# A change to a kernel

A Trainium2 kernel in Tile for eight cores. Each change is traced through the code before it is run; then its result is given, and at the end why.

## The inputs

From the reference program:

~~~python
D_MODEL = 1024
BATCH = 1
SEQ = 256
DEPTH = 1
D_MIX = D_MODEL
MOBA_HEADS = 8
MOBA_HEAD_DIM = 64
MOBA_WIDTH = MOBA_HEADS * MOBA_HEAD_DIM
MOBA_BLOCK = 256
MOBA_TOPK = 3
MOBA_QCHUNK = 128
ROPE_THETA = 500000.0
ROPE_DIM = MOBA_HEAD_DIM // 4
DN_HEADS = 4
DN_KEY_DIM = 128
DN_VAL_DIM = 128
DN_QK_WIDTH = DN_HEADS * DN_KEY_DIM
DN_WIDTH = DN_HEADS * DN_VAL_DIM
DN_CONV = 4
DN_CONV_CH = 2 * DN_QK_WIDTH + DN_WIDTH
DN_CHUNK = 64
IN_SPLITS = (MOBA_WIDTH, MOBA_WIDTH, MOBA_WIDTH, MOBA_WIDTH,
             DN_QK_WIDTH, DN_QK_WIDTH, DN_WIDTH, DN_WIDTH, DN_HEADS, DN_HEADS)
D_IN = sum(IN_SPLITS)
NORM_EPS = 1e-6
NEG_INF = -1e30
kernel_name = "hymba_moba_gated_deltanet_layer"
_drawn_inputs = setup_float32
def setup_float32(seed: int = 0) -> dict:
    key = jax.random.key(0)
    ks = jax.random.split(key, 12)
    f32 = jnp.float32
    nrm = lambda k_, shape: jax.random.normal(k_, shape, f32)
    x = nrm(ks[0], (BATCH, SEQ, D_MODEL))
    c = nrm(ks[1], (BATCH, D_MODEL))
    ada_w = nrm(ks[2], (DEPTH, D_MODEL, 3 * D_MODEL)) * (0.5 * D_MODEL ** -0.5)
    ada_b = 0.01 * nrm(ks[3], (DEPTH, 3 * D_MODEL))
    pre_norm_w = 1.0 + 0.02 * nrm(ks[4], (DEPTH, D_MODEL))
    post_norm_w = 1.0 + 0.02 * nrm(ks[5], (DEPTH, D_MODEL))
    w_in = nrm(ks[6], (DEPTH, D_MODEL, D_IN)) * D_MODEL ** -0.5
    conv_w = nrm(ks[7], (DEPTH, DN_CONV, DN_CONV_CH)) * DN_CONV ** -0.5
    a_log = jnp.log(jax.random.uniform(ks[8], (DEPTH, DN_HEADS), f32, 1.0, 16.0))
    dt = jnp.exp(jax.random.uniform(ks[9], (DEPTH, DN_HEADS), f32, math.log(0.001), math.log(0.1)))
    dt_bias = dt + jnp.log(-jnp.expm1(-dt))
    dn_norm_w = 1.0 + 0.02 * nrm(ks[10], (DEPTH, DN_VAL_DIM))
    w_out = nrm(ks[11], (DEPTH, D_MIX, D_MODEL)) * D_MIX ** -0.5
    return {"x": x, "c": c, "ada_w": ada_w, "ada_b": ada_b, "pre_norm_w": pre_norm_w,
            "post_norm_w": post_norm_w, "w_in": w_in, "conv_w": conv_w, "a_log": a_log,
            "dt_bias": dt_bias, "dn_norm_w": dn_norm_w, "w_out": w_out}
def setup_float32(seed=0):
    import zlib
    import numpy as np
    out = dict(_drawn_inputs(seed))
    spreads = {}
    factors = {'ada_b': 4.716, 'pre_norm_w': 6.122, 'post_norm_w': 22.603, 'dn_norm_w': 27.97}
    for name, (base, spread) in spreads.items():
        noise = np.random.default_rng([zlib.crc32(name.encode()), seed]).standard_normal(out[name].shape)
        drawn = base * np.exp(spread * noise) if base else spread * noise
        out[name] = __import__('jax').numpy.asarray(drawn.astype(out[name].dtype))
    for name, factor in factors.items():
        out[name] = (out[name] * factor).astype(out[name].dtype)
    return out
def setup_inputs():
    return {k: jnp.asarray(v).astype(jnp.bfloat16) for k, v in setup_float32(0).items()}
~~~

## The kernel

This version passes the check below. Lines that stand in the diff are not repeated here, as marked.

~~~python
import numpy as np
import ml_dtypes
import concourse.bass as bass
from concourse import mybir
BF = mybir.dt.bfloat16
F32 = mybir.dt.float32
ACT = mybir.ActivationFunctionType
OP = mybir.AluOpType
AX = mybir.AxisListType
GROUPS = [list(range(8))]
NEG = -1e30
def input_shard_spec():
    eight = ("core_a", "core_b", "hbm")
    return {"c": (None, eight), "ada_w": (None, eight, None)}
def _consts():
    i = np.arange(128)
# ... lines 17 to 27 stand in the diff
    m_caus = np.where(r >= c, 0.0, NEG)
    i16 = ((i[:, None] % 16) == np.arange(16)[None, :]).astype(np.float64)
    perm = np.zeros((128, 128))
    for base in (0, 64):
        for a in range(8):
            perm[base + a + 8, base + a] = 1.0
            perm[base + a, base + a + 8] = 1.0
    blk = ((r % 32) == (c % 32)).astype(np.float64)
    t = np.arange(256, dtype=np.float64)
    inv = np.power(500000.0, -np.arange(0, 16, 2, dtype=np.float64) / 16.0)
    ang = t[None, :] * inv[:, None]
    cos = np.ones((128, 256))
    sin = np.zeros((128, 256))
    for base in (0, 64):
        cos[base : base + 8] = np.cos(ang)
# ... lines 43 to 49 stand in the diff
def kernel(tc, ins, outs):
    nc = tc.nc
    out = outs[0]
    ci, ca, cbm = _consts()
    ci_d = nc.inline_tensor(ci, name="ci")
    ca_d = nc.inline_tensor(ca, name="ca")
    cb_d = nc.inline_tensor(cbm, name="cbm")
    PE, DVE, SC, GP = nc.tensor, nc.vector, nc.scalar, nc.gpsimd
    ld = nc.sync.dma_start
    with tc.sbuf_pool(name="sb", bufs=1) as sb, tc.psum_pool(name="ps", bufs=1) as psp, tc.manual_schedule():
        bk = [psp.tile([128, 512], F32, name=f"bank{i}") for i in range(8)]
        def st(shape, dt=BF, name=None):
            return sb.tile(list(shape), dt, name=name)
        def mm(o, l, r, a=True, z=True, **kw):
            PE.matmul(o, lhsT=l, rhs=r, start=a, stop=z, **kw)
        def coll(out_t):
            h = tc.collective(replica_groups=GROUPS, shared_outs=[out_t], sems=1)
            return h, h.__enter__()
        ada = st([128, 3072], name="ada")
        ld(out=ada[:, 0:1024], in_=ins["ada_w"][0, :, 0:1024])
        c_sb = st([128, 1], name="c_sb")
        SC.dma_start(out=c_sb[:], in_=ins["c"][0, :].rearrange("(p o) -> p o", o=1))
        ld(out=ada[:, 1024:2048], in_=ins["ada_w"][0, :, 1024:2048])
        SC.preload_act_table_set("natural_log_exp_and_others")
        x_sb = st([128, 2, 1024], name="x_sb")
        xr = ins["x"][0, :, :].rearrange("(t p) d -> p t d", p=128)
        ld(out=x_sb[:, 0, :], in_=xr[:, 0, :])
        ld(out=x_sb[:, 1, :], in_=xr[:, 1, :])
        Ic = st([128, 128], name="Ic")
        ld(out=Ic[:], in_=ci_d[:, :])
        I = Ic[:]
        pid = nc.sync.partition_id()
        par = pid % 2
        hd = pid // 2
        h128 = hd * 128
# ... lines 85 to 92 stand in the diff
        w3 = st([128, 8, 192], name="w3")
        wo = st([128, 8, 1024], name="wo")
        xg = st([128, 256], name="xg")
        mhalf = st([128, 2], F32, name="mhalf")
        GP.memset(mhalf[:], -0.5)
        phalf = st([128, 2], F32, name="phalf")
# ... lines 99 to 106 stand in the diff
        gh128 = ghd * 128
        dpar = DVE.partition_id() % 2
        rows = st([44, 128], name="rows")
        cw3 = ins["conv_w"][0, :, :].rearrange("t (g n) -> t g n", g=3)
        GP.dma_start(out=rows[0:12, :], in_=cw3[:, :, bass.ds(gh128, 128)])
        GP.dma_start(out=rows[12:36, :], in_=ins["ada_b"][0, :].rearrange("(m p) -> m p", p=128))
        GP.dma_start(out=rows[36:44, :], in_=ins["pre_norm_w"][0, :].rearrange("(m p) -> m p", p=128))
# ... lines 114 to 128 stand in the diff
        SC.activation(ec[:], c_sb[:], ACT.Exp, scale=-1.0)
        DVE.tensor_scalar(ec[:], ec[:], 1.0, None, OP.add)
        DVE.reciprocal(ec[:], ec[:])
        scb = st([128, 1], name="scb")
        DVE.tensor_tensor(scb[:], ec[:], c_sb[:], OP.mult)
        pmod = bk[4]
# ... lines 135 to 140 stand in the diff
        rsx = st([128, 2], F32, name="rsx")
        lnx = st([128, 2], F32, name="lnx")
        dgx = st([128, 2, 128], name="dgx")
        def xsq(t):
            SC.activation(junk[:], x_sb[:, t, 0:512], ACT.Square, accum_out=ssx[:, 2 * t : 2 * t + 1])
            DVE.scalar_tensor_tensor(
                junk2[:], x_sb[:, t, 512:1024], 1.0, x_sb[:, t, 512:1024], OP.mult, OP.mult,
                accum_out=ssx[:, 2 * t + 1 : 2 * t + 2],
            )
        def xadd(t):
            DVE.tensor_tensor(lnx[:, t : t + 1], ssx[:, 2 * t : 2 * t + 1], ssx[:, 2 * t + 1 : 2 * t + 2], OP.add)
        def xln(t):
            l1 = lnx[:, t : t + 1]
            SC.activation(l1, l1, ACT.Ln, scale=1.0 / 1024, bias=epsx[:])
            SC.activation(rsx[:, t : t + 1], l1, ACT.Exp, scale=-0.5)
        def xdg(t):
            DVE.tensor_scalar(dgx[:, t, :], I, rsx[:, t : t + 1], None, OP.mult)
            for c in range(8):
# ... lines 159 to 165 stand in the diff
        warm(bk[7], 5)
        inc = cc1.remote_dma_broadcast_einops(mall[:], mpart[:], remote_sem=cc1.sems[0], repeat="R p f -> S p R f")
        first = ld(out=w1[:, 0:4, 0:128], in_=wr[:, 0:4, bass.ds(h128 + 2560, 128)])
        tc.add_manual_dep(
            first.ins, hold.ins.name,
# ... lines 171 to 178 stand in the diff
        ld(out=w1[:, :, 128:256], in_=wr[:, :, bass.ds(h128 + 2048, 128)])
        ld(out=w3[:, :, 0:64], in_=wr[:, :, bass.ds(pid * 64 + 1024, 64)])
        ld(out=w3[:, :, 64:128], in_=wr[:, :, bass.ds(pid * 64 + 1536, 64)])
        ld(out=w3[:, :, 128:192], in_=wr[:, :, bass.ds(pid * 64 + 3584, 64)])
        ld(out=ada[:, 2048:3072], in_=ins["ada_w"][0, :, 2048:3072])
        wsrc = ins["w_out"][0, :, :].rearrange("(s r p) n -> s p r n", s=2, p=64)
        ld(out=wo[0:64, :, :], in_=wsrc[0])
        ld(out=wo[64:128, :, :], in_=wsrc[1])
        for g in range(4):
            ld(out=xg[32 * g : 32 * g + 32, :], in_=ins["x"][0, bass.ds(pid * 32, 32), 256 * g : 256 * g + 256])
        cc1.wait_inc(cc1.sems[0], inc, acquire=[mall[:]])
        h1.__exit__(None, None, None)
        msum = st([128, 16], F32, name="msum")
        prow = bk[4][:, 64:108]
        mm(prow, rows[:], I[0:44, 0:44])
        pc = st([128, 44], F32, name="pc")
        xadd(0)
        xsq(1)
        xln(0)
        xadd(1)
        xdg(0)
        xln(1)
        DVE.tensor_copy(pc[:], prow)
        xdg(1)
        DVE.tensor_reduce(msum[:], mall[:].rearrange("p r f -> p f r"), AX.X, OP.add)
        DVE.tensor_tensor(msum[:], msum[:], pc[:, 12:28], OP.add)
        DVE.scalar_tensor_tensor(msum[:, 8:16], msum[:, 8:16], 1.0, pc[:, 36:44], OP.add, OP.mult)
        dgw = st([128, 12, 128], name="dgw")
        for g3 in (1, 2):
            for t in range(4):
                j = 3 * t + g3
                GP.tensor_scalar(dgw[:, j, :], I, pc[:, j : j + 1], None, OP.mult)
# ... lines 211 to 226 stand in the diff
        def conv(o, j):
# ... lines 228 to 255 stand in the diff
        DVE.tensor_tensor(gl[:], g[:], gh[:], OP.subtract)
# ... lines 257 to 304 stand in the diff
        mm(pA[:, 128:256], k1, k1)
        mm(pA[:, 256:384], k1, k0)
        ksq = st([128, 256], name="ksq")
        DVE.tensor_tensor(ksq[:], kT, kT, OP.mult)
# ... lines 309 to 338 stand in the diff
            DVE.scalar_tensor_tensor(T[:, b, :], pAd[:, b, :], s_(b), DTIN[:, b, :], OP.mult, OP.mult)
# ... lines 340 to 420 stand in the diff
                MT[:, b, :].rearrange("p (a j) -> p a j", j=16),
                RT8[:, b, :].unsqueeze(1).to_broadcast([128, 8, 16]),
# ... lines 423 to 477 stand in the diff
        DVE.tensor_copy(gpart[:], pgt)
        inc = cc2.remote_dma_broadcast_einops(gall[:], gpart[:], remote_sem=cc2.sems[0], repeat="R p f -> S p R f")
        cc2.wait_inc(cc2.sems[0], inc, acquire=[gall[:]])
        h2.__exit__(None, None, None)
        oall = st([128, 8, 32], name="oall")
        h3, cc3 = coll(oall[:])
        cf32 = st([128, 256], F32, name="cf32")
        GP.tensor_copy(cf32[:, 0:128], I)
        GP.tensor_copy(cf32[:, 128:256], BLK)
        IF, BLKF = cf32[:, 0:128], cf32[:, 128:256]
        dnw = st([128, 64], name="dnw")
        GP.dma_start(out=dnw[:], in_=ins["dn_norm_w"][:, bass.ds(gpar * 64, 64)].to_broadcast([128, 64]))
        pnw = st([128, 256], name="pnw")
        for g in range(4):
            GP.dma_start(
# ... lines 493 to 573 stand in the diff
        fall = st([128, 8, 256], name="fall")
        h4 = tc.collective(replica_groups=GROUPS, shared_outs=[fall[:]], sems=2)
# ... lines 576 to 582 stand in the diff
                    py[32 * g4 : 32 * g4 + 32, 0:256], oall[:, r, :], wo[:, r, 256 * g4 : 256 * g4 + 256],
                    r == 0, r == 7, tile_position=(0, 32 * g4),
                )
        ysq = st([128, 1], F32, name="ysq")
        jy = st([128, 256], F32, name="jy")
        SC.activation(jy[:], py[:, 0:256], ACT.Square, accum_out=ysq[:])
        pys = bk[3]
        mm(pys[:, 0:1], BLKF, ysq[:])
        ry = st([128, 1], F32, name="ry")
        SC.activation(ry[:], pys[:, 0:1], ACT.Ln, scale=1.0 / 1024, bias=epsx[:])
        SC.activation(ry[:], ry[:], ACT.Exp, scale=-0.5)
        yg = st([128, 256], F32, name="yg")
        DVE.tensor_tensor(yg[:], py[:, 0:256], gp[:], OP.mult)
        fin = st([128, 256], name="fin")
        od = out[0, :, :].rearrange("(r t) n -> t r n", t=32)
        DVE.scalar_tensor_tensor(fin[:], yg[:], ry[:], xg[:], OP.mult, OP.add)
        incs = []
        for hf in range(2):
            s64 = slice(64 * hf, 64 * hf + 64)
            incs.append(
                cc4.remote_dma_broadcast_einops(
                    fall[s64], fin[s64, :], remote_sem=cc4.sems[hf], repeat="R p f -> S p R f"
                )
            )
        for hf in range(2):
            s64 = slice(64 * hf, 64 * hf + 64)
            cc4.wait_inc(cc4.sems[hf], incs[hf], acquire=[fall[s64]])
            for g in (2 * hf, 2 * hf + 1):
                e = nc.sync if g % 2 == 0 else SC
                e.dma_start(out=od[:, :, 256 * g : 256 * g + 256], in_=fall[32 * g : 32 * g + 32, :, :])
        h4.__exit__(None, None, None)
~~~

## The check

Each version is built for the chip and then run in the instruction-level simulator with its race detector on. The run must end, and the outputs must be finite and agree with the reference within bounds. A version can fail by a data race, a semaphore race, a deadlock, NaN or inf, wrong values, a read of memory that it has not written, or a refusal by the build. The simulator fills memory that was never written with NaN and refuses most reads of bytes that still belong to an earlier tile. Tile gives a tile its slot at its first write; tiles of one tag take their slots in the order in which the code first writes them, while other ready work may be reordered; a deadlock over slots is found when the kernel is built. The race detector takes semaphore waits and drains, with what follows from them, as order. Queue order serves between TensorE's matmuls and transposes, except in the row-tile case below; on another engine it does not order a compute instruction's write after an earlier compute instruction's read, whatever the distance. It also counts as data races, when nothing orders them, two engines on one PSUM bank and 32-partition quadrant, reads included; two matmuls from different row tiles of one tiling mode into one bank and quadrant; and two Pool instructions in which different Q7 cores both read or both write the same 16 partitions, the cores being counted from each operand's start partition. A wait on an engine's compute instruction covers its earlier compute instructions. Most reads of SBUF or PSUM bytes last written under another tensor's name are refused, padding included.

## Change 1, to the kernel above

~~~diff
--- before.py
+++ after.py
@@ -17,11 +17,8 @@
     r, c = i[:, None], i[None, :]
     ident = np.eye(128)
     upper = (r <= c).astype(np.float64)
-    ones = np.ones((128, 128))
     same = (r // 16) == (c // 16)
     bd = same.astype(np.float64)
-    m_u = np.where(r <= c, 0.0, NEG)
-    m_s = np.where(r > c, 0.0, -NEG)
     m_in = (same & (r > c)).astype(np.float64)
     m_int = (same & (r < c)).astype(np.float64)
     m_off = (~same & (r > c)).astype(np.float64)
@@ -43,7 +40,7 @@
         cos[base + 8 : base + 16] = np.cos(ang)
         sin[base : base + 8] = -np.sin(ang)
         sin[base + 8 : base + 16] = np.sin(ang)
-    a = np.concatenate([upper, upper, ones, ones, m_u, m_s, m_in, m_int, m_off, bd, i16], axis=1)
+    a = np.concatenate([upper, 1.0 - upper, -upper, m_in, m_int, m_off, bd, i16], axis=1)
     b = np.concatenate([m_caus, perm, blk, cos, sin], axis=1)
     f = lambda z: z.astype(ml_dtypes.bfloat16)
     return f(ident), f(a), f(b)
@@ -85,8 +82,7 @@
         wr = ins["w_in"][0, :, :].rearrange("(c p) n -> p c n", p=128)
         wg = st([128, 8, 5], name="wg")
         ld(out=wg[:], in_=wr[:, :, bass.ds(hd + 4096, 5)])
-        A = st([128, 1296], name="A")
-        ld(out=A[:, 0:768], in_=ca_d[:, 0:768])
+        A = st([128, 912], name="A")
         Bc = st([128, 896], name="Bc")
         w1 = st([128, 8, 384], name="w1")
         w2 = st([128, 8, 128], name="w2")
@@ -99,8 +95,13 @@
         GP.memset(phalf[:], 0.5)
         epsx = st([128, 1], F32, name="epsx")
         GP.memset(epsx[:], 1e-6)
+        one1 = st([128, 1], name="one1")
+        GP.memset(one1[:], 1.0)
+        ONE1 = one1[:]
         pad = st([128, 3, 259], name="pad")
         GP.memset(pad[:, :, 0:3], 0.0)
+        mall = st([128, 8, 16], F32, name="mall")
+        h1, cc1 = coll(mall[:])
         gpid = GP.partition_id()
         gpar = gpid % 2
         ghd = gpid // 2
@@ -114,15 +115,9 @@
         adt = st([128, 2], name="adt")
         GP.dma_start(out=adt[:, 0:1], in_=ins["a_log"][:, bass.ds(ghd, 1)].to_broadcast([128, 1]))
         GP.dma_start(out=adt[:, 1:2], in_=ins["dt_bias"][:, bass.ds(ghd, 1)].to_broadcast([128, 1]))
-        mall = st([128, 8, 16], F32, name="mall")
-        h1, cc1 = coll(mall[:])
-        UPP, UU1, UU = A[:, 128:256], A[:, 128:512], A[:, 0:256]
-        UU_1 = A[:, 0:384]
-        ONES = A[:, 256:384]
-        M_U, M_S = A[:, 512:640], A[:, 640:768]
-        M_IN, M_INT, M_OFF, BD = A[:, 768:896], A[:, 896:1024], A[:, 1024:1152], A[:, 1152:1280]
-        I16 = A[:, 1280:1296]
-        ONE1 = A[:, 256:257]
+        UPP, LOW, NUPP = A[:, 0:128], A[:, 128:256], A[:, 256:384]
+        M_IN, M_INT, M_OFF, BD = A[:, 384:512], A[:, 512:640], A[:, 640:768], A[:, 768:896]
+        I16 = A[:, 896:912]
         M_CAUS, PERM, BLK = Bc[:, 0:128], Bc[:, 128:256], Bc[:, 256:384]
         COS, SIN = Bc[:, 384:640], Bc[:, 640:896]
         ec = st([128, 1], F32, name="ec")
@@ -135,6 +130,7 @@
         for m in range(16):
             mm(pmod[:, m : m + 1], ada[:, 128 * m : 128 * m + 128], scb[:])
         mpart = st([128, 16], F32, name="mpart")
+        hold = DVE.tensor_copy(mpart[:], pmod[:, 0:16])
         ssx = st([128, 4], F32, name="ssx")
         junk = st([128, 512], F32, name="junk")
         junk2 = st([128, 512], F32, name="junk2")
@@ -159,7 +155,6 @@
                 o = 256 * (c % 2) + 128 * t
                 mm(bk[c // 2][:, o : o + 128], x_sb[:, t, 128 * c : 128 * c + 128], dgx[:, t, :])
         xsq(0)
-        hold = DVE.tensor_copy(mpart[:], pmod[:, 0:16])
         def warm(b, n):
             for _ in range(n):
                 mm(b[:], ada[:, 0:128], ada[:, 0:512])
@@ -171,8 +166,9 @@
             mybir.DependencyInfo(mybir.DependencyClass.Sync, mybir.DependencyReason.DATA), reason="order",
         )
         ld(out=w1[:, 4:8, 0:128], in_=wr[:, 4:8, bass.ds(h128 + 2560, 128)])
+        ld(out=A[:, 0:384], in_=ca_d[:, 0:384])
         ld(out=w1[:, :, 256:384], in_=wr[:, :, bass.ds(h128 + 3072, 128)])
-        ld(out=A[:, 768:1296], in_=ca_d[:, 768:1296])
+        ld(out=A[:, 384:912], in_=ca_d[:, 384:912])
         ld(out=w2[:, :, 0:64], in_=wr[:, :, bass.ds(pid * 64, 64)])
         ld(out=w2[:, :, 64:128], in_=wr[:, :, bass.ds(pid * 64 + 512, 64)])
         ld(out=Bc[:], in_=cb_d[:, :])
@@ -211,16 +207,25 @@
         hT = st([128, 8, 256], name="hT")
         pg = bk[5]
         pk, pv, pq = bk[6][:, 0:256], bk[7][:, 0:256], bk[7][:, 256:512]
-        for c in range(8):
+        nea = st([128, 1], F32, name="nea")
+        SC.activation(nea[:], adt[:, 0:1], ACT.Exp)
+        dtf = st([128, 1], F32, name="dtf")
+        GP.tensor_copy(dtf[:], adt[:, 1:2])
+        GP.tensor_scalar(nea[:], nea[:], -1.0, None, OP.mult)
+        order = [0, 2, 1, 3, 4, 6, 5, 7]
+        for n, c in enumerate(order):
             src = bk[c // 2][:, 256 * (c % 2) : 256 * (c % 2) + 256]
             sc, sh = msum[:, 8 + c : 9 + c], msum[:, c : c + 1]
-            if c % 2 == 0:
+            if n % 2 == 0:
                 DVE.tensor_scalar(hT[:, c, :], src, sc, sh, OP.mult, OP.add)
             else:
                 SC.activation(hT[:, c, :], src, ACT.Identity, scale=sc, bias=sh)
             for t in range(2):
-                mm(pg[:, 8 * t : 8 * t + 5], hT[:, c, 128 * t : 128 * t + 128], wg[:, c, :], c == 0 and t == 0, c == 7 and t == 1)
-            mm(pk, w1[:, c, 0:128], hT[:, c, :], c == 0, c == 7)
+                mm(
+                    pg[:, 8 * t : 8 * t + 5], hT[:, c, 128 * t : 128 * t + 128], wg[:, c, :],
+                    n == 0 and t == 0, n == 7 and t == 1,
+                )
+            mm(pk, w1[:, c, 0:128], hT[:, c, :], n == 0, n == 7)
         def proj_f(p, w, lo, c0=0, c1=8):
             for c in range(c0, c1):
                 mm(p, w[:, c, lo : lo + 128], hT[:, c, :], c == 0, c == 7)
@@ -228,28 +233,21 @@
             for t in range(4):
                 mm(o, dgw[:, 3 * t + [2, 1, 0][j], :], pad[:, j, t : t + 256], t == 0, t == 3)
         proj_f(pv, w1, 256)
-        SC.copy(pad[:, 1, 3:259], pk)
-        ck, cv, cq = bk[4][:, 0:256], bk[6][:, 0:256], bk[7][:, 0:256]
+        ck, cv, cq = bk[4][:, 0:256], bk[6][:, 0:256], bk[7][:, 256:512]
         conv(ck, 1)
-        ea = st([128, 1], F32, name="ea")
-        SC.activation(ea[:], adt[:, 0:1], ACT.Exp)
-        dtf = st([128, 1], F32, name="dtf")
-        DVE.tensor_copy(dtf[:], adt[:, 1:2])
         pgv = pg[:, 0:16].rearrange("p (t f) -> p t f", t=2)
         u = st([128, 2], F32, name="u")
         DVE.tensor_scalar(u[:], pgv[:, :, 4], dtf[:], None, OP.add)
         au = st([128, 2], F32, name="au")
         DVE.scalar_tensor_tensor(au[:], u[:], -1.0, u[:], OP.mult, OP.max)
+        DVE.tensor_copy(pad[:, 1, 3:259], pk)
         beta = st([128, 2], F32, name="beta")
         SC.activation(beta[:], pgv[:, :, 0], ACT.Exp, scale=-1.0)
         SC.activation(au[:], au[:], ACT.Exp, scale=-1.0)
         SC.activation(au[:], au[:], ACT.Ln, bias=1.0)
         SC.preload_act_table_set("exp_and_others")
         g = st([128, 2], F32, name="g")
-        for t in range(4):
-            DVE.tensor_scalar(dgw[:, 3 * t, :], I, pc[:, 3 * t : 3 * t + 1], None, OP.mult)
         DVE.scalar_tensor_tensor(g[:], u[:], 0.0, au[:], OP.max, OP.add)
-        DVE.tensor_scalar(g[:], g[:], ea[:], -1.0, OP.mult, OP.mult)
         gh = st([128, 2], name="gh")
         gl = st([128, 2], name="gl")
         DVE.tensor_copy(gh[:], g[:])
@@ -257,48 +255,26 @@
         DVE.tensor_copy(pad[:, 0, 3:259], pv)
         DVE.tensor_scalar(beta[:], beta[:], 1.0, None, OP.add)
         DVE.reciprocal(beta[:], beta[:])
-        pC = bk[5][:, 16:18]
-        for i, gg in enumerate((gh, gl)):
-            mm(pC[:, 0:1], UPP, gg[:, 0:1], i == 0, i == 1)
-        for i, gg in enumerate((gh, gl)):
-            mm(pC[:, 1:2], ONES, gg[:, 0:1], i == 0, False)
-            mm(pC[:, 1:2], UPP, gg[:, 1:2], False, i == 1)
-        gc = st([128, 4], F32, name="gc")
-        DVE.tensor_copy(gc[:, 0:2], pC)
-        DVE.tensor_scalar(gc[:, 2:4], gc[:, 0:2], -1.0, None, OP.mult)
-        pG2, pG = bk[1], bk[0]
-        for i, gg in enumerate((gh, gl)):
-            mm(pG2[:, 0:384], gg[:, 0:1].to_broadcast([128, 128]), UU_1, i == 0, False)
-            mm(pG2[:, 256:384], gg[:, 1:2].to_broadcast([128, 128]), UPP, False, False)
-        mm(pG2[:, 0:128], I, M_S, False, False)
-        mm(pG2[:, 256:384], I, M_S, False, True)
-        for i, gg in enumerate((gh, gl)):
-            mm(pG[:, 0:384], gg[:, 0:1].to_broadcast([128, 128]), UU1, i == 0, False)
-            mm(pG[:, 128:384], gg[:, 1:2].to_broadcast([128, 128]), UU, False, False)
-        mm(pG[:, 0:128], I, M_U, False, False)
-        mm(pG[:, 256:384], I, M_U, False, True)
+        wide = lambda z: z.to_broadcast([128, 128])
+        pX, pY = bk[1], bk[0]
+        for b in range(2):
+            o = pX[:, 128 * b : 128 * b + 128]
+            for i, gg in enumerate((gh, gl)):
+                mm(o, wide(gg[:, b : b + 1]), UPP, i == 0, False)
+                mm(o, NUPP, wide(gg[:, b : b + 1]), False, i == 1)
         conv(cv, 0)
-        pm = bk[5][:, 256:512]
-        proj_f(pm, w2, 0)
         th = [st([128, 256], F32, name=f"th{j}") for j in range(3)]
         act = st([128, 3, 256], name="act")
         vT, kT, qT = act[:, 0, :], act[:, 1, :], act[:, 2, :]
-        def silu2(j, c):
-            SC.activation(th[j][:], c, ACT.Tanh, scale=0.5)
-            DVE.scalar_tensor_tensor(act[:, j, :], th[j][:], 1.0, c, OP.add, OP.mult)
-        silu2(1, ck)
-        DS = st([128, 3, 128], name="DS")
-        DSf = DS[:].rearrange("p a b -> p (a b)")
-        SC.activation(DSf[:, 0:128], pG2[:, 0:128], ACT.Exp, bias=gc[:, 0:1], scale=-1.0)
-        SC.activation(DSf[:, 128:384], pG2[:, 128:384], ACT.Exp, bias=gc[:, 1:2], scale=-1.0)
-        DT = st([128, 3, 128], name="DT")
-        DTf = DT[:].rearrange("p a b -> p (a b)")
-        SC.activation(DTf[:, 0:256], pG[:, 0:256], ACT.Exp, bias=gc[:, 2:3])
-        SC.activation(DTf[:, 256:384], pG[:, 256:384], ACT.Exp, bias=gc[:, 3:4])
-        bc2 = lambda m: m.unsqueeze(1).to_broadcast([128, 2, 128])
-        DIN = st([128, 2, 128], name="DIN")
-        DTIN = st([128, 2, 128], name="DTIN")
-        DOFF = st([128, 2, 128], name="DOFF")
+        aX = st([128, 256], F32, name="aX")
+        aX1 = st([128, 256], F32, name="aX1")
+        DVE.tensor_scalar(aX1[:], pX[:, 0:256], -1.0, None, OP.mult)
+        DVE.tensor_tensor(aX[:], pX[:, 0:256], aX1[:], OP.max)
+        SC.activation(th[1][:], ck, ACT.Tanh, scale=0.5)
+        E = st([128, 2, 128], name="E")
+        fl = lambda z: z.rearrange("p a b -> p (a b)")
+        SC.activation(fl(E[:]), aX[:], ACT.Exp, scale=nea[:])
+        DVE.scalar_tensor_tensor(kT, th[1][:], 1.0, ck, OP.add, OP.mult)
         pA = bk[2]
         k0, k1 = kT[:, 0:128], kT[:, 128:256]
         mm(pA[:, 0:128], k0, k0)
@@ -309,30 +285,20 @@
         pS = bk[3][:, 64:66]
         for t in range(2):
             mm(pS[:, t : t + 1], ksq[:, 128 * t : 128 * t + 128], ONE1)
-        qk = st([128, 256], name="qk")
-        SC.copy(qk[:], pm)
-        SC.activation(th[0][:], cv, ACT.Tanh, scale=0.5)
-        rt = st([128, 256], name="rt")
-        qc = st([128, 256], name="qc")
-        mq = st([64, 256], name="mq")
-        mk = st([64, 256], name="mk")
-        proj_f(pq, w1, 128)
-        prm = bk[5][:, 0:256]
-        mm(prm, PERM, qk[:])
-        ptm = bk[0][:, 0:384]
-        def proj_t(t, c0=0, c1=8):
-            for c in range(c0, c1):
-                mm(ptm[:, 192 * t : 192 * t + 192], hT[:, c, 128 * t : 128 * t + 128], w3[:, c, :], c == 0, c == 7)
-        DVE.tensor_tensor(DIN[:], DS[:, 0::2, :], bc2(M_IN), OP.mult)
+        bc2 = lambda m: m.unsqueeze(1).to_broadcast([128, 2, 128])
+        DIN = st([128, 2, 128], name="DIN")
+        DTIN = st([128, 2, 128], name="DTIN")
+        DOFF = st([128, 2, 128], name="DOFF")
+        DVE.tensor_tensor(DIN[:], E[:], bc2(M_IN), OP.mult)
+        DVE.tensor_tensor(DTIN[:], E[:], bc2(M_INT), OP.mult)
         sk = st([128, 2], F32, name="sk")
         K = st([128, 2, 128], name="K1")
         T = st([128, 2, 128], name="T1")
         pAd = pA[:, 0:256].rearrange("p (a b) -> p a b", a=2)
+        DVE.tensor_scalar(sk[:], pS, 4e-6, None, OP.add)
         DVE.tensor_tensor(K[:], pAd, DIN[:], OP.mult)
-        DVE.tensor_scalar(sk[:], pS, 4e-6, None, OP.add)
         ss = st([128, 2], F32, name="ss")
         DVE.reciprocal(ss[:], sk[:])
-        DVE.tensor_tensor(DTIN[:], DT[:, 0::2, :], bc2(M_INT), OP.mult)
         DVE.scalar_tensor_tensor(ss[:], ss[:], -1.0, beta[:], OP.mult, OP.mult)
         s_ = lambda b: ss[:, b : b + 1]
         for b in range(2):
@@ -340,81 +306,85 @@
         bs = st([128, 2], F32, name="bs")
         GP.tensor_scalar(bs[:], sk[:], 0.25, None, OP.mult)
         GP.tensor_tensor(bs[:], bs[:], phalf[:], OP.pow)
-        GP.tensor_tensor(qc[:], qk[:], COS, OP.mult)
-        DVE.tensor_tensor(rt[:], prm, SIN, OP.mult)
-        fl = lambda z: z.rearrange("p a b -> p (a b)")
-        RTp = [bk[3][:, 0:32], bk[3][:, 32:64]]
-        def tk_mm(p, T, K, wantT=True):
+        for i, gg in enumerate((gh, gl)):
+            mm(pY[:, 0:128], UPP, wide(gg[:, 1:2]), i == 0, False)
+            mm(pY[:, 0:128], wide(gg[:, 0:1]), LOW, False, i == 1)
+        for i, gg in enumerate((gh, gl)):
+            mm(pY[:, 128:256], LOW, wide(gg[:, 0:1]), i == 0, False)
+            mm(pY[:, 128:256], wide(gg[:, 1:2]), UPP, False, i == 1)
+        DX = st([128, 256], name="DX")
+        SC.activation(th[0][:], cv, ACT.Tanh, scale=0.5)
+        SC.activation(DX[:], pY[:, 0:256], ACT.Exp, scale=nea[:])
+        pm = bk[5][:, 256:512]
+        proj_f(pm, w2, 0)
+        qk = st([128, 256], name="qk")
+        SC.copy(qk[:], pm)
+        bT, bK, bR, bY = bk[1], bk[4], bk[3], bk[2]
+        def tk_mm(T, K, wantT=True):
             for b in range(2):
-                mm(p[:, 256 + 128 * b : 384 + 128 * b], T[:, b, :], K[:, b, :])
+                mm(bK[:, 128 * b : 128 * b + 128], T[:, b, :], K[:, b, :])
             if wantT:
-                for b in range(2):
-                    mm(p[:, 128 * b : 128 * b + 128], K[:, b, :], T[:, b, :])
-        def rt_mm(i, K, RT):
-            p = RTp[i % 2]
+                mm(bK[:, 256:384], K[:, 1, :], T[:, 1, :])
+                mm(bT[:, 0:128], K[:, 0, :], T[:, 0, :])
+        def tk_ev(i):
+            K = st([128, 2, 128], name=f"K{i}")
+            T = st([128, 2, 128], name=f"T{i}")
+            SC.copy(fl(K[:]), bK[:, 0:256])
+            DVE.tensor_scalar(T[:, 0, :], bT[:, 0:128], s_(0), None, OP.mult)
+            SC.activation(T[:, 1, :], bK[:, 256:384], ACT.Copy, scale=s_(1))
+            return T, K
+        def rt_mm(K, RT):
             for b in range(2):
-                mm(p[:, 16 * b : 16 * b + 16], K[:, b, :], RT(b))
-            return p
-        def rt_ev(p, RT, nm):
+                mm(bR[:, 16 * b : 16 * b + 16], K[:, b, :], RT(b))
+        def rt_ev(RT, nm):
             r = st([128, 2, 16], name=nm)
             for b in range(2):
-                DVE.scalar_tensor_tensor(r[:, b, :], p[:, 16 * b : 16 * b + 16], s_(b), RT(b), OP.mult, OP.add)
+                DVE.scalar_tensor_tensor(r[:, b, :], bR[:, 16 * b : 16 * b + 16], s_(b), RT(b), OP.mult, OP.add)
             return r
-        def tk_ev(p, i):
-            K = st([128, 2, 128], name=f"K{i}")
-            T = st([128, 2, 128], name=f"T{i}")
-            SC.copy(fl(K[:]), p[:, 256:512])
-            DVE.tensor_scalar(T[:, 0, :], p[:, 0:128], s_(0), None, OP.mult)
-            SC.activation(T[:, 1, :], p[:, 128:256], ACT.Copy, scale=s_(1))
-            return T, K
-        tk_mm(bk[4], T, K)
-        pr = rt_mm(1, K, lambda b: I16)
-        T2, K2 = tk_ev(bk[4], 2)
+        tk_mm(T, K)
+        rt_mm(K, lambda b: I16)
+        prm = bk[5][:, 0:256]
+        mm(prm, PERM, qk[:])
+        proj_f(pq, w1, 128, 0, 4)
+        T2, K2 = tk_ev(2)
+        RT1 = rt_ev(lambda b: I16, "RT1")
+        qc = st([128, 256], name="qc")
+        GP.tensor_tensor(qc[:], qk[:], COS, OP.mult)
+        DVE.tensor_tensor(DOFF[:], E[:], bc2(M_OFF), OP.mult)
+        rt = st([128, 256], name="rt")
+        DVE.tensor_tensor(rt[:], prm, SIN, OP.mult)
+        tk_mm(T2, K2)
+        rt_mm(K2, lambda b: RT1[:, b, :])
+        proj_f(pq, w1, 128, 4, 8)
+        T4, K4 = tk_ev(4)
+        RT2 = rt_ev(lambda b: RT1[:, b, :], "RT2")
         SC.copy(pad[:, 2, 3:259], pq)
-        RT1 = rt_ev(pr, lambda b: I16, "RT1")
+        KO = st([128, 2, 128], name="KO")
+        BKt = st([128, 3, 128], name="BKt")
+        mq = st([64, 256], name="mq")
+        mk = st([64, 256], name="mk")
+        DVE.scalar_tensor_tensor(vT, th[0][:], 1.0, cv, OP.add, OP.mult)
         DVE.tensor_tensor(mq[:], qc[0:64, :], rt[0:64, :], OP.add)
+        tk_mm(T4, K4, False)
+        rt_mm(K4, lambda b: RT2[:, b, :])
+        conv(cq, 2)
+        pV = bk[6][:, 0:256]
+        for t in range(2):
+            mm(pV[:, 128 * t : 128 * t + 128], vT[:, 128 * t : 128 * t + 128], I)
+        K8 = st([128, 2, 128], name="K8")
+        SC.copy(fl(K8[:]), bK[:, 0:256])
+        RT4 = rt_ev(lambda b: RT2[:, b, :], "RT4")
         DVE.tensor_tensor(mk[:], qc[64:128, :], rt[64:128, :], OP.add)
-        tk_mm(bk[1], T2, K2)
-        pr = rt_mm(2, K2, lambda b: RT1[:, b, :])
-        og = st([128, 2, 128], name="og")
-        P = st([128, 384], name="P")
-        mx = st([128, 2], F32, name="mx")
-        sm = st([128, 2], F32, name="sm")
+        DVE.tensor_tensor(KO[:], pAd, DOFF[:], OP.mult)
+        for t in range(2):
+            SC.activation(BKt[:, t, :], pV[:, 128 * t : 128 * t + 128], ACT.Copy, scale=bs[:, t : t + 1])
+        rt_mm(K8, lambda b: RT4[:, b, :])
         sp = bk[5]
         for t in range(2):
             lo, n = 128 * t, 128 * (t + 1)
             mm(sp[:, lo : lo + n], mq[:, 128 * t : 128 * t + 128], mk[:, 0:n], True, False)
             mm(sp[:, lo + n - 128 : lo + n], I, M_CAUS, False, True)
-        T4, K4 = tk_ev(bk[1], 4)
-        RT2 = rt_ev(pr, lambda b: RT1[:, b, :], "RT2")
-        KO = st([128, 2, 128], name="KO")
-        BKt = st([128, 3, 128], name="BKt")
-        DVE.tensor_tensor(DOFF[:], DS[:, 0::2, :], bc2(M_OFF), OP.mult)
-        DVE.tensor_tensor(KO[:], pAd, DOFF[:], OP.mult)
-        DVE.scalar_tensor_tensor(vT, th[0][:], 1.0, cv, OP.add, OP.mult)
-        tk_mm(bk[4], T4, K4, False)
-        pr = rt_mm(3, K4, lambda b: RT2[:, b, :])
-        pV = bk[6][:, 0:256]
-        for t in range(2):
-            mm(pV[:, 128 * t : 128 * t + 128], vT[:, 128 * t : 128 * t + 128], I)
-        conv(cq, 2)
-        K8 = st([128, 2, 128], name="K8")
-        SC.copy(fl(K8[:]), bk[4][:, 256:512])
-        RT4 = rt_ev(pr, lambda b: RT2[:, b, :], "RT4")
-        for t in range(2):
-            lo, n = 128 * t, 128 * (t + 1)
-            DVE.tensor_reduce(mx[:, t : t + 1], sp[:, lo : lo + n], AX.X, OP.max)
-        DVE.tensor_scalar(mx[:], mx[:], -0.125, None, OP.mult)
-        for t in range(2):
-            lo, n = 128 * t, 128 * (t + 1)
-            SC.activation(
-                P[:, lo : lo + n], sp[:, lo : lo + n], ACT.Exp, bias=mx[:, t : t + 1], scale=0.125,
-                accum_out=sm[:, t : t + 1],
-            )
-        DVE.tensor_tensor(BKt[:, 2, :], pA[:, 256:384], DS[:, 1, :], OP.mult)
-        pr = rt_mm(4, K8, lambda b: RT4[:, b, :])
-        proj_t(0)
-        RT8 = rt_ev(pr, lambda b: RT4[:, b, :], "RT8")
+        RT8 = rt_ev(lambda b: RT4[:, b, :], "RT8")
         MT = st([128, 2, 128], name="MT")
         for b in range(2):
             DVE.tensor_tensor(
@@ -423,55 +393,67 @@
                 BD.rearrange("p (a j) -> p a j", j=16),
                 OP.mult,
             )
-        for t in range(2):
-            SC.activation(BKt[:, t, :], pV[:, 128 * t : 128 * t + 128], ACT.Copy, scale=bs[:, t : t + 1])
-        def y_mm(p, T, Y, add):
-            for lo, n, b in ((0, 128, 0), (128, 256, 1)):
+        DVE.tensor_tensor(BKt[:, 2, :], pA[:, 256:384], DX[:, 0:128], OP.mult)
+        SC.activation(th[2][:], cq, ACT.Tanh, scale=0.5)
+        def y_mm(T, Y, add):
+            for o, lo, n, b in ((bR[:, 0:128], 0, 128, 0), (bY[:, 0:256], 128, 256, 1)):
                 if add:
-                    mm(p[:, lo : lo + n], I, Y[:, lo : lo + n], True, False)
-                mm(p[:, lo : lo + n], T[:, b, :], Y[:, lo : lo + n], not add, True)
-        def ev(i, p, py, wantK):
+                    mm(o, I, Y[:, lo : lo + n], True, False)
+                mm(o, T[:, b, :], Y[:, lo : lo + n], not add, True)
+        def n_mm(l, r):
+            for b in range(2):
+                mm(bT[:, 128 * b : 128 * b + 128], l[:, b, :], r[:, b, :])
+        def nk_mm(l, r):
+            for b in range(2):
+                mm(bK[:, 128 * b : 128 * b + 128], l[:, b, :], r[:, b, :])
+        def ev(i, wantK):
             NT = st([128, 2, 128], name=f"NT{i}")
             Y = st([128, 384], name=f"Y{i}")
             NK = None
             if wantK:
                 NK = st([128, 2, 128], name=f"NK{i}")
-                SC.copy(fl(NK[:]), p[:, 256:512])
+                SC.copy(fl(NK[:]), bK[:, 0:256])
             for b in range(2):
-                DVE.tensor_scalar(NT[:, b, :], p[:, 128 * b : 128 * b + 128], s_(b), None, OP.mult)
-            SC.copy(Y[:, 128:384], py[:, 128:384])
-            DVE.tensor_copy(Y[:, 0:128], py[:, 0:128])
+                DVE.tensor_scalar(NT[:, b, :], bT[:, 128 * b : 128 * b + 128], s_(b), None, OP.mult)
+            SC.copy(Y[:, 128:384], bY[:, 0:256])
+            DVE.tensor_copy(Y[:, 0:128], bR[:, 0:128])
             return NT, NK, Y
-        p = bk[1]
-        for b in range(2):
-            mm(p[:, 128 * b : 128 * b + 128], KO[:, b, :], MT[:, b, :])
-        for b in range(2):
-            mm(p[:, 256 + 128 * b : 384 + 128 * b], MT[:, b, :], KO[:, b, :])
-        y_mm(bk[4], MT, fl(BKt[:]), False)
+        ptm = bk[0][:, 0:384]
+        def proj_t(t):
+            for c in range(8):
+                mm(ptm[:, 192 * t : 192 * t + 192], hT[:, c, 128 * t : 128 * t + 128], w3[:, c, :], c == 0, c == 7)
+        n_mm(KO, MT)
+        nk_mm(MT, KO)
+        y_mm(MT, fl(BKt[:]), False)
+        proj_t(0)
+        NT, NK, Y = ev(1, True)
+        P = st([128, 384], name="P")
+        mx = st([128, 2], F32, name="mx")
+        sm = st([128, 2], F32, name="sm")
+        for t in range(2):
+            lo, n = 128 * t, 128 * (t + 1)
+            DVE.tensor_reduce(mx[:, t : t + 1], sp[:, lo : lo + n], AX.X, OP.max)
+        DVE.tensor_scalar(mx[:], mx[:], -0.125, None, OP.mult)
+        n_mm(NK, NT)
+        nk_mm(NT, NK)
+        y_mm(NT, Y, True)
         proj_t(1)
-        NT, NK, Y = ev(1, p, bk[4], True)
-        ptv = ptm.rearrange("p (t f) -> p t f", t=2)
-        gz = st([128, 2, 128], name="gz")
-        mvs = st([128, 2, 64], name="mvs")
-        thg = st([128, 2, 128], F32, name="thg")
-        SC.activation(th[2][:], cq, ACT.Tanh, scale=0.5)
+        NT2, NK2, Y2 = ev(2, True)
+        for t in range(2):
+            lo, n = 128 * t, 128 * (t + 1)
+            SC.activation(
+                P[:, lo : lo + n], sp[:, lo : lo + n], ACT.Exp, bias=mx[:, t : t + 1], scale=0.125,
+                accum_out=sm[:, t : t + 1],
+            )
         DVE.scalar_tensor_tensor(qT, th[2][:], 1.0, cq, OP.add, OP.mult)
-        tk_mm(bk[2], NT, NK)
-        y_mm(bk[3], NT, Y, True)
-        pPT = bk[6]
-        for j in range(3):
-            mm(pPT[:, 128 * j : 128 * j + 128], P[:, 128 * j : 128 * j + 128], I)
-        NT2, NK2, Y2 = ev(2, bk[2], bk[3], True)
-        PmT = st([128, 384], name="PmT")
-        DVE.tensor_copy(PmT[:], pPT[:, 0:384])
         qsq = st([128, 256], name="qsq")
         GP.tensor_tensor(qsq[:], qT, qT, OP.mult)
-        SC.activation(thg[:], ptv[:, :, 64:192], ACT.Tanh, scale=0.5)
-        DVE.tensor_copy(mvs[:], ptv[:, :, 0:64])
-        DVE.scalar_tensor_tensor(gz[:], thg[:], 1.0, ptv[:, :, 64:192], OP.add, OP.mult)
+        DTm = st([128, 3, 128], name="DTm")
+        GP.tensor_tensor(DTm[:, 0::2, :], E[:], bc2(UPP), OP.mult)
+        GP.tensor_copy(DTm[:, 1, :], DX[:, 128:256])
         gall = st([128, 8, 8], F32, name="gall")
         h2, cc2 = coll(gall[:])
-        pgt = bk[0][:, 400:408]
+        pgt = bk[5][:, 480:488]
         for m in range(8):
             mm(pgt[:, m : m + 1], ada[:, 2048 + 128 * m : 2048 + 128 * m + 128], scb[:])
         gpart = st([128, 8], F32, name="gpart")
@@ -493,81 +475,93 @@
                 out=pnw[32 * g : 32 * g + 32, :],
                 in_=ins["post_norm_w"][:, 256 * g : 256 * g + 256].to_broadcast([32, 256]),
             )
-        p = bk[1]
-        for b in range(2):
-            mm(p[:, 128 * b : 128 * b + 128], NK2[:, b, :], NT2[:, b, :])
-        y_mm(bk[4], NT2, Y2, True)
+        n_mm(NK2, NT2)
+        y_mm(NT2, Y2, True)
         pP = bk[7][:, 0:384]
         mm(pP[:, 0:256], k0, qT)
         mm(pP[:, 256:384], k1, qT[:, 128:256])
-        NT4, _, Y4 = ev(3, p, bk[4], False)
-        GP.tensor_scalar(dnw[:], dnw[:], -0.5, None, OP.mult)
-        GP.tensor_tensor(gz[:, :, 64:128], gz[:, :, 64:128], dnw[:].unsqueeze(1).to_broadcast([128, 2, 64]), OP.mult)
-        p = bk[2]
-        mm(p[:, 0:128], I, Y4[:, 0:128], True, False)
-        mm(p[:, 0:128], NT4[:, 0, :], Y4[:, 0:128], False, True)
-        mm(p[:, 128:256], Y4[:, 256:384], I, True, False)
-        mm(p[:, 128:256], Y4[:, 256:384], NT4[:, 1, :], False, True)
-        mm(p[:, 256:384], I, Y4[:, 128:256], True, False)
-        mm(p[:, 256:384], NT4[:, 1, :], Y4[:, 128:256], False, True)
+        pPT = bk[6]
+        for j in range(3):
+            mm(pPT[:, 128 * j : 128 * j + 128], P[:, 128 * j : 128 * j + 128], I)
+        NT4, _, Y4 = ev(3, False)
+        ptv = ptm.rearrange("p (t f) -> p t f", t=2)
+        gz = st([128, 2, 128], name="gz")
+        mvs = st([128, 2, 64], name="mvs")
+        thg = st([128, 2, 128], F32, name="thg")
+        SC.activation(thg[:], ptv[:, :, 64:192], ACT.Tanh, scale=0.5)
+        PT = st([128, 384], name="PT")
+        PmT = st([128, 384], name="PmT")
+        SC.copy(PmT[:], pPT[:, 0:384])
+        mm(bR[:, 0:128], I, Y4[:, 0:128], True, False)
+        mm(bR[:, 0:128], NT4[:, 0, :], Y4[:, 0:128], False, True)
+        mm(bY[:, 0:128], Y4[:, 256:384], I, True, False)
+        mm(bY[:, 0:128], Y4[:, 256:384], NT4[:, 1, :], False, True)
+        mm(bY[:, 128:256], I, Y4[:, 128:256], True, False)
+        mm(bY[:, 128:256], NT4[:, 1, :], Y4[:, 128:256], False, True)
         U1 = st([128, 128], name="U1")
         ZY = st([128, 256], name="ZY")
-        PT = st([128, 384], name="PT")
-        SC.copy(ZY[:], p[:, 128:384])
-        DVE.tensor_scalar(U1[:], p[:, 0:128], s_(0), None, OP.mult)
-        DVE.tensor_tensor(PT[:], pP, DTf, OP.mult)
-        pS2 = bk[6][:, 0:2]
+        SC.copy(ZY[:], bY[:, 0:256])
+        DVE.tensor_tensor(PT[:], pP, fl(DTm[:]), OP.mult)
+        DVE.tensor_scalar(U1[:], bR[:, 0:128], s_(0), None, OP.mult)
+        SC.preload_act_table_set("natural_log_exp_and_others")
+        pS2 = bk[5][:, 0:2]
         for t in range(2):
             mm(pS2[:, t : t + 1], qsq[:, 128 * t : 128 * t + 128], ONE1)
-        pom = bk[0]
+        bU = bT
+        mm(bU[:, 0:128], I, ZY[:, 128:256], True, False)
+        mm(bU[:, 0:128], ZY[:, 0:128], U1[:], False, True)
+        po = [bk[4], bk[3]]
+        mm(po[0][:, 0:128], PT[:, 0:128], U1[:])
+        mm(po[1][:, 0:128], PT[:, 128:256], U1[:], True, False)
+        U2 = st([128, 128], name="U2")
+        DVE.tensor_scalar(U2[:], bU[:, 0:128], s_(1), None, OP.mult)
+        mm(po[1][:, 0:128], PT[:, 256:384], U2[:], False, True)
+        og = st([128, 2, 128], name="og")
+        fo = st([128, 2], F32, name="fo")
+        jk = st([128, 128], F32, name="jk")
+        eo = st([128, 2], F32, name="eo")
+        DVE.tensor_copy(mvs[:], ptv[:, :, 0:64])
+        DVE.scalar_tensor_tensor(gz[:], thg[:], 1.0, ptv[:, :, 64:192], OP.add, OP.mult)
+        pom = bk[6]
         for t in range(2):
             for j in range(t + 1):
                 mm(
                     pom[:, 64 * t : 64 * t + 64], PmT[:, 128 * (t + j) : 128 * (t + j) + 128], mvs[:, j, :],
                     j == 0, j == t,
                 )
+        DVE.tensor_scalar(eo[:], pS2, 4e-6, 1.28e-4, OP.add, OP.mult)
+        GP.tensor_scalar(dnw[:], dnw[:], -0.5, None, OP.mult)
+        GP.tensor_tensor(gz[:, :, 64:128], gz[:, :, 64:128], dnw[:].unsqueeze(1).to_broadcast([128, 2, 64]), OP.mult)
         DVE.tensor_scalar(sm[:], sm[:], 2.0, None, OP.mult)
         DVE.reciprocal(sm[:], sm[:])
-        mm(bk[3][:, 0:128], I, ZY[:, 128:256], True, False)
-        mm(bk[3][:, 0:128], ZY[:, 0:128], U1[:], False, True)
-        po = [bk[4], bk[1]]
-        mm(po[0][:, 0:128], PT[:, 0:128], U1[:])
-        mm(po[1][:, 0:128], PT[:, 128:256], U1[:], True, False)
-        U2 = st([128, 128], name="U2")
-        DVE.tensor_scalar(U2[:], bk[3][:, 0:128], s_(1), None, OP.mult)
-        mm(po[1][:, 0:128], PT[:, 256:384], U2[:], False, True)
+        gsum = st([128, 8], F32, name="gsum")
+        DVE.tensor_reduce(gsum[:], gall[:].rearrange("p r f -> p f r"), AX.X, OP.add)
         for t in range(2):
             DVE.scalar_tensor_tensor(
                 og[:, t, 0:64], pom[:, 64 * t : 64 * t + 64], sm[:, t : t + 1], gz[:, t, 0:64], OP.mult, OP.mult
             )
-        fo = st([128, 2], F32, name="fo")
-        jk = st([128, 128], F32, name="jk")
-        eo = st([128, 2], F32, name="eo")
-        DVE.tensor_scalar(eo[:], pS2, 4e-6, 1.28e-4, OP.add, OP.mult)
-        gsum = st([128, 8], F32, name="gsum")
-        DVE.tensor_reduce(gsum[:], gall[:].rearrange("p r f -> p f r"), AX.X, OP.add)
         DVE.tensor_tensor(gsum[:], gsum[:], pc[:, 28:36], OP.add)
-        pgb = bk[2]
+        pgb = bk[7]
         gv = gsum[:].rearrange("p (g u) -> p u g", u=2)
         grep = st([128, 2, 4, 32], F32, name="grep")
+        for t in range(2):
+            SC.activation(jk[:], po[t][:, 0:128], ACT.Square, accum_out=fo[:, t : t + 1])
+            SC.activation(fo[:, t : t + 1], fo[:, t : t + 1], ACT.Ln, scale=1.0 / 128, bias=eo[:, t : t + 1])
+            SC.activation(fo[:, t : t + 1], fo[:, t : t + 1], ACT.Exp, scale=-0.5)
+        pOT = [bk[2], bk[0]]
+        payload = st([128, 8, 32], name="payload")
         for uu in range(2):
-            DVE.tensor_copy(grep[:, uu, :, :], gv[:, uu, :].unsqueeze(2).to_broadcast([128, 4, 32]))
+            GP.tensor_copy(grep[:, uu, :, :], gv[:, uu, :].unsqueeze(2).to_broadcast([128, 4, 32]))
             mm(pgb[:, 128 * uu : 128 * uu + 128], grep[:, uu, :, :].rearrange("p a b -> p (a b)"), IF)
-        SC.preload_act_table_set("natural_log_exp_and_others")
-        for t in range(2):
-            SC.activation(jk[:], po[t][:, 0:128], ACT.Square, accum_out=fo[:, t : t + 1])
-        for t in range(2):
-            SC.activation(fo[:, t : t + 1], fo[:, t : t + 1], ACT.Ln, scale=1.0 / 128, bias=eo[:, t : t + 1])
-        SC.activation(fo[:], fo[:], ACT.Exp, scale=-0.5)
         for t in range(2):
             DVE.scalar_tensor_tensor(
                 og[:, t, 64:128], po[t][:, bass.ds(dpar * 64, 64)], fo[:, t : t + 1], gz[:, t, 64:128], OP.mult, OP.mult
             )
-        pOT = bk[6]
-        payload = st([128, 8, 32], name="payload")
-        for t in range(2):
-            mm(pOT[:, 128 * t : 128 * t + 128], og[:, t, :], I)
-        DVE.tensor_copy(payload[:].rearrange("p a b -> p (a b)"), pOT[:, 0:256])
+            mm(pOT[t][:, 0:128], og[:, t, :], I)
+            DVE.tensor_copy(
+                payload[:, 4 * t : 4 * t + 4, :].rearrange("p a b -> p (a b)"), pOT[t][:, 0:128]
+            )
+        warm(bk[1], 5)
         inc = cc3.remote_dma_broadcast_einops(oall[:], payload[:], remote_sem=cc3.sems[0], rearrange="R p S f -> S p R f")
         cc3.wait_inc(cc3.sems[0], inc, acquire=[oall[:]])
         h3.__exit__(None, None, None)
@@ -576,7 +570,7 @@
         cc4 = h4.__enter__()
         gp = st([128, 256], F32, name="gp")
         DVE.tensor_tensor(gp[:], pgb[:, 0:256], pnw[:], OP.mult)
-        py = bk[5]
+        py = bk[4]
         for r in range(8):
             for g4 in range(4):
                 mm(
~~~

### Trace

1. The diff in order.
- `_consts`: `ones`, `m_u`, `m_s` go; `a` is now `upper, 1.0 - upper, -upper, m_in, m_int, m_off, bd, i16`.
- `A` shrinks to [128, 912]; its first load moves.
- New `one1` by `GP.memset`; `mall` and `h1` are opened earlier.
- Views `UPP, LOW, NUPP, M_IN...I16` re-indexed.
- `hold` moves ahead of the x statistics; the `A` loads come after it.
- hT loop: `order`, engine by `n`; `nea` and `dtf` on SC and GP.
- Gate section: the ACT copy into `pad[:, 1, 3:259]` goes, a DVE copy comes later; `ea` and the `dgw[:, 3 * t, :]` loop go.
- Decay: `pX` (bank 1), `pY` (bank 0), `aX`, `E`, `DX` replace `DS`, `DT`, `gc`.
- The solve uses fixed banks `bT, bK, bR, bY` = 1, 4, 3, 2.
- Softmax, `PT`, `pgt` (bank 5), `pom` (bank 6), `pgb` (bank 7), `pOT` (banks 2, 0), `py` (bank 4) move.

2. Constants. Seven 128-column blocks give 896, plus 16 gives 912, which is the new width of `A`. `I16 = A[:, 896:912]` ends there; `BD` is 768:896. The loads 0:384 and 384:912 cover the whole tile. Every old view (`ONES`, `M_U`, `M_S`, `UU`) has lost its users in the diff. `ONE1` is bytes of `one1`, written by its memset before `mm(pS[...], ksq, ONE1)`. Closed.

3. `hold`. `first` on the sync queue depends on `hold`, which needs `pmod`, which needs `scb` and `ada[:, 0:2048]`. Those loads precede `first` on the queue, so there is no cycle. The `A` loads lie behind `first`, but nothing before `hold` reads `A`. The earlier `h1` has `mall` still used only by `cc1` up to its `wait_inc`. Closed.

4. hT loop. Trip n=0: c=0, bank 0, DVE. n=1: c=2, bank 1, ACT. n=2: c=1, bank 0, DVE. n=7: c=7, bank 3, ACT. All eight c appear once. `pg` starts once at n=0, t=0 in bank 5; columns 8:13 find clear bits and overwrite, as the Trainium skill's PSUM page describes for a second group without `first_mm`. `pk` starts at n=0 and stops at n=7. `proj_f(pv, w1, 256)` still starts at c=0. Closed.

5. The conv operands. Order in the new code after the hT loop:
`proj_f(pv, w1, 256)`
`ck, cv, cq = bk[4][:, 0:256], ...`
`conv(ck, 1)`
then `dtf`-based `u`, `au`, and only then
`DVE.tensor_copy(pad[:, 1, 3:259], pk)`.
Question: who writes `pad[:, 1, 3:259]` before the conv? `conv` does `mm(o, dgw[:, 3 * t + [2, 1, 0][j], :], pad[:, j, t : t + 256], ...)`. For j=1, t=0 it reads columns 0..255; t=1 reads 1..256; t=3 reads 3..258.
Writers of `pad`: `GP.memset(pad[:, :, 0:3], 0.0)` gives columns 0..2 only. The removed line `SC.copy(pad[:, 1, 3:259], pk)` was the only earlier write of the rest. Its replacement is traced after the four matmuls. Tile takes dependencies from the traced order, so the late copy is a write after a read, held behind the conv, and never a producer for it. Under `tc.manual_schedule()` nothing printed puts it earlier. So t=0 reads 253 unwritten columns per partition. This is a fault on every schedule.

6. The conv weights for j=2. `[2, 1, 0][2]` is 0, so `conv(cq, 2)` reads `dgw[:, 0]`, `dgw[:, 3]`, `dgw[:, 6]`, `dgw[:, 9]`. The unchanged GP loop is `for g3 in (1, 2):`, which writes j = 1, 4, 7, 10 and 2, 5, 8, 11. The removed DVE loop `DVE.tensor_scalar(dgw[:, 3 * t, :], I, pc[:, 3 * t : 3 * t + 1], ...)` wrote 0, 3, 6, 9, and no added line does so. A second, later read of unwritten bytes. For j=0 the index is 3t+2, written by GP; `pad[:, 0, 3:259]` is copied from `pv` before `conv(cv, 0)`, so that conv is sound.

7. Is there any earlier content in those bytes? The pool has `bufs=1` and each `st` has its own name, and no tile of `pad` is written under another name. The bytes are fresh, NaN-filled. `dgw` being diagonal does not help: zero times NaN is still NaN in the sum over partitions, so all of `ck` would be spoiled, then `kT` and the solve.

8. Decay algebra, for completeness. `mm(o, wide(gg), UPP)` gives G[n], and `mm(o, NUPP, wide(gg))` gives -G[m]. `aX` is the absolute difference, and `scale=nea[:]` with `nea` = -exp(a_log) gives the decay. `pY[:, 0:128]` is G1[m] plus the tail of block 0 after n, matching `pA[:, 256:384]` (k1 against k0). `pY[:, 128:256]` is its transpose for `DTm[:, 1, :]`. `aX1` lies in SBUF, so `DVE.tensor_tensor(aX[:], pX[:, 0:256], aX1[:], OP.max)` has a single PSUM input. Sound.

9. Accumulation groups in shared banks. In `pX`, b=0 ends before b=1's start clears bank 1's bits; in `pY` the first half stops before the second starts. `proj_f(pq, ..., 0, 4)` and `(4, 8)` straddle matmuls in banks 1, 3 and 4 only, so bank 7's bits survive. `po[1]` in bank 3 stays open over no other bank-3 matmul. Sound.

10. Engine rules. New GP work (`nea`, `dtf`, `DTm`, `grep`) names SBUF operands only. `pgt` at bank 5 columns 480:488 is apart from `sp` 0:384; Tile serialises engines sharing a bank. `py` in bank 4 follows the `fo` and `og` reads of `po[0]`. `payload` is written in two halves covering 0:8 before `cc3`. No further suspicion stands.

11. Weighing. The first fault met is `conv(ck, 1)` reading `pad[:, 1, 3:259]` ahead of its only writer; it is certain, as is the later read of `dgw[:, 3 * t, :]`. The failure is a read of never-written memory; the only doubt is whether it surfaces as the read itself or as the NaN that fills those bytes. The forecast names the read.

Verdict before the run: it reads memory that it has not written, or goes out of bounds (chance of passing: 3 in 100).

### Result

The version read memory that it had not written, or went out of bounds.

~~~text
concourse.bass_interp.WorkerFailure: Worker process crashed during simulation: 1 (exit code 1), 2 (exit code 1), 3 (exit code 1), 4 (exit code 1), 5 (exit code 1), 6 (exit code 1), 7 (exit code 1), 8 (exit code 1)
Worker 1 raised RuntimeError: Attempt to read data for sbuf tensor pad_140 (id: 22) accessed memory that's partially uninitialized
(The other workers' errors are in this exception's `raised`, and on stderr.)
~~~

## Trying a fix

Step 5 found it: the message's `pad` (`pad_140`, worker 1) is the tile whose `pad[:, 1, 3:259]` `conv(ck, 1)` reads before its copy. Step 6's `dgw[:, 3 * t, :]` slip is also mended: copy first, and the existing GP loop covers `g3` 0.

~~~diff
--- before.py
+++ after.py
@@ -201,5 +201,5 @@
         DVE.scalar_tensor_tensor(msum[:, 8:16], msum[:, 8:16], 1.0, pc[:, 36:44], OP.add, OP.mult)
         dgw = st([128, 12, 128], name="dgw")
-        for g3 in (1, 2):
+        for g3 in (1, 2, 0):
             for t in range(4):
                 j = 3 * t + g3
@@ -234,4 +234,5 @@
                 mm(o, dgw[:, 3 * t + [2, 1, 0][j], :], pad[:, j, t : t + 256], t == 0, t == 3)
         proj_f(pv, w1, 256)
+        DVE.tensor_copy(pad[:, 1, 3:259], pk)
         ck, cv, cq = bk[4][:, 0:256], bk[6][:, 0:256], bk[7][:, 256:512]
         conv(ck, 1)
@@ -241,5 +242,4 @@
         au = st([128, 2], F32, name="au")
         DVE.scalar_tensor_tensor(au[:], u[:], -1.0, u[:], OP.mult, OP.max)
-        DVE.tensor_copy(pad[:, 1, 3:259], pk)
         beta = st([128, 2], F32, name="beta")
         SC.activation(beta[:], pgv[:, :, 0], ACT.Exp, scale=-1.0)
~~~

The copy on DVE now follows the finished `pk` and precedes `conv(ck, 1)`, so all 259 columns are written. The GP loop writes all twelve blocks of `dgw` before `conv(cq, 2)`. No tile or bank is added, and the copy still precedes the reuse of bank 6 by `cv`. The remaining risk is a fault in the rewritten solve or the moved banks that the crash hid; the reads and groups there look ordered. Chance of passing: 84 in 100.

The patched version passed the check.

The run confirms that the patched version passes; it was not run on a chip. The patch cures both reads. The `g3` hunk and the moved copy were tested together, so neither is proven alone. It gives up the later place of the copy: `conv(ck, 1)` now waits for it. The `dgw` blocks could instead be written on DVE again, anywhere before `conv(cq, 2)`.

## Why change 1 failed

The deciding rule is the check's: bytes never written may as a rule not be read by a plain matmul, such as those of `conv`. From the code, a copy traced after a read is a write after that read, so it can only wait for the reader and never feed it. Before the change, `SC.copy(pad[:, 1, 3:259], pk)` ahead of the conv and the DVE loop over `dgw[:, 3 * t, :]` protected these reads.

On a chip the fault would do harm too: by the code, the key convolution would use whatever bytes lay in SBUF instead of `pk`, and the `dgw` blocks would likewise be leftovers. No chip run shows the values.

The trace in hindsight. The forecast was right. Step 5 decided it by setting the conv's reads against the writers of `pad`; the count of 253 unwritten columns holds. Step 6's indices 0, 3, 6, 9 against the GP loop's 1, 4, 7, 10 and 2, 5, 8, 11 also hold. The result settles step 11's doubt between a refused read and NaN: the read was refused. No run showed the second fault in step 6 by itself, and the patched version does not have it, since its GP loop writes those blocks before `conv(cq, 2)`. Neither step rested on lines that are not printed, as every left-out part of the kernel, lines 211 to 226 and 228 to 255 included, stands in the diff.

To carry over. When a change moves a copy to another engine or drops a block of small writes, find for each later reader, such as each `conv` call, the write traced before it for every slice it reads, padding columns and weight blocks included.
